# A change to a kernel

A Trainium2 kernel in raw Bass. Each change is traced through the code before it is run; then its result is given, and at the end why.

## The inputs

From the reference program:

~~~python
D_MODEL = 1024
BATCH = 1
SEQ = 512
DEPTH = 1
N_MEM = 256
POOL_WIDTH = D_MODEL
POOL_WINDOWS = (2, 4, 8, 16)
POOL_GROUPS = len(POOL_WINDOWS)
POOL_GROUP_DIM = POOL_WIDTH // POOL_GROUPS
LRU_WIDTH = D_MODEL
LRU_HEADS = 8
LRU_HEAD_DIM = LRU_WIDTH // LRU_HEADS
LRU_CONV = 4
LRU_C = 8.0
SCONV_WIDTH = D_MODEL
SCONV_K = 3
N_BRANCH = 3
SPLIT_POINTS = (POOL_WIDTH,
                POOL_WIDTH + LRU_WIDTH,
                POOL_WIDTH + LRU_WIDTH + SCONV_WIDTH,
                POOL_WIDTH + LRU_WIDTH + 2 * SCONV_WIDTH,
                POOL_WIDTH + LRU_WIDTH + 3 * SCONV_WIDTH)
IN_COLS = POOL_WIDTH + LRU_WIDTH + 3 * SCONV_WIDTH + N_BRANCH * D_MODEL
X_HEADS = 4
X_HEAD_DIM = D_MODEL // X_HEADS
D_FF = -(-8 * D_MODEL // (3 * 256)) * 256
ALPHA = (2 * DEPTH) ** 0.25
BETA = (8 * DEPTH) ** -0.25
LN_EPS = 1e-5
kernel_name = "hybrid_pool_rglru_shortconv_deepnorm"
~~~

The reference program's inputs, by name, type and shape:

~~~text
x: float32 [1, 512, 1024]
mem: float32 [1, 256, 1024]
w_in: float32 [1, 1024, 8192]
b_in: float32 [1, 8192]
pool_w: float32 [1, 4, 256, 256]
pool_scale: float32 [1, 1024]
lru_conv_w: float32 [1, 4, 1024]
lru_conv_b: float32 [1, 1024]
lru_w_r: float32 [1, 8, 128, 128]
lru_b_r: float32 [1, 1024]
lru_w_i: float32 [1, 8, 128, 128]
lru_b_i: float32 [1, 1024]
lru_lambda: float32 [1, 1024]
lru_w_out: float32 [1, 1024, 1024]
sconv_w: float32 [1, 3, 1024]
sconv_w_out: float32 [1, 1024, 1024]
w_mix_out: float32 [1, 1024, 1024]
xa_w_q: float32 [1, 1024, 1024]
xa_w_k: float32 [1, 1024, 1024]
xa_w_v: float32 [1, 1024, 1024]
xa_w_o: float32 [1, 1024, 1024]
ffn_w_gate: float32 [1, 1024, 2816]
ffn_w_up: float32 [1, 1024, 2816]
ffn_w_down: float32 [1, 2816, 1024]
ln_g: float32 [1, 3, 1024]
ln_b: float32 [1, 3, 1024]
~~~

## The kernel

This version passes the check below. Parts that the changes do not touch are left out, as marked.

~~~python
from contextlib import ExitStack
import concourse.bass as bass
from concourse import mybir
ALU = mybir.AluOpType
ACT = mybir.ActivationFunctionType
AX = mybir.AxisListType
F32 = mybir.dt.float32
F32R = mybir.dt.float32r
P = 128
SPLIT_SLOTS = 4
RAW_SLOTS = 2
LOOKAHEAD = SPLIT_SLOTS - 1
# ... lines 13 to 23 left out
    def __init__(self, sem, credit=0):
        self.sem, self.credit = sem, credit
    def done(self, n):
        return n + (1 + self.credit)
def hybrid_layer(nc, x, mem, w_in, b_in, pool_w, pool_scale, lru_conv_w, lru_conv_b, lru_w_r, lru_b_r,
                 lru_w_i, lru_b_i, lru_lambda, lru_w_out, sconv_w, sconv_w_out, w_mix_out, xa_w_q,
                 xa_w_k, xa_w_v, xa_w_o, ffn_w_gate, ffn_w_up, ffn_w_down, ln_g, ln_b, out):
    _, SEQ, D = x.shape
# ... lines 32 to 35 left out
    KT = D // P
# ... lines 37 to 47 left out
    A_BODY = len(A_ORDER)
    A_ITERS = GROUPS
    B_SET, B_SETS, B_OUTS = 7, 6, 8
    Y_SETS = (B_SETS, B_SETS + 1)
    Y_FIRST = B_SET * B_SETS + B_OUTS
    B_STEPS = Y_FIRST + 2 * B_SET
    F_FIRST, F_SET, F_SETS = 4, 7, (HT - 2) // 2
# ... lines 55 to 57 left out
    B0 = A0 + A_BODY * A_ITERS
# ... lines 59 to 63 left out
    G_FIRST, G_SET, G_SETS, G_GROUP = 8, 7, 2, 8
    G_PLAIN = HT - G_GROUP
    STEPS = G0 + G_PLAIN + G_SET * G_SETS
    with ExitStack() as ctx:
        def sb(name, shape, dt=F32, where=ctx):
            return where.enter_context(nc.sbuf_tensor(name, shape, dt))
        def signal(name, credit=0):
            return Signal(ctx.enter_context(nc.semaphore(name)), credit)
# ... lines 72 to 102 left out
        with ExitStack() as scope:
            sb("to_xb", [P, 48], F32, scope)
            xb = sb("xb", [P, 4, 4, 256], F32R, scope)
        act32 = sb("act32", [P, KT, SEQ])
        sb("past_xb", [P, 64])
        TILES = KT * SEQ
        with ExitStack() as scope:
# ... lines 110 to 128 left out
        with ExitStack() as scope:
# ... lines 130 to 132 left out
        with ExitStack() as scope:
            sb("to_rows", [P, 5 * TILES + 1024 + 3 * SEQ + 48], F32, scope)
            rows = sb("rows", [P, 2, P], F32, scope)
            tok1 = sb("tok1", [P, POOL_PAD], F32, scope)
        with ExitStack() as scope:
            sb("to_gates", [P, 2 * TILES], F32, scope)
            gates = sb("gates", [P, 2, KT, SEQ], F32, scope)
# ... lines 140 to 147 stand in the diff
            lru_l = sb("lru_l", [P, KT, SEQ], F32R, scope)
            cnv_l = sb("cnv_l", [P, KT, SEQ], F32R, scope)
        with ExitStack() as scope:
# ... lines 151 to 164 stand in the diff
            sb("to_memT", [P, T_AT + 16 - 4 * TILES - MT * D], F32, scope)
            memT_h = sb("memT_h", [P, KT, M], F32R, scope)
            memT_l = sb("memT_l", [P, KT, M], F32R, scope)
            pT_h = sb("pT_h", [P, MT, SEQ], F32R, scope)
            pT_l = sb("pT_l", [P, MT, SEQ], F32R, scope)
        with ExitStack() as scope:
# ... lines 171 to 175 left out
        with ExitStack() as scope:
# ... lines 177 to 191 left out
        with ExitStack() as scope:
# ... lines 193 to 197 left out
        ps = ctx.enter_context(nc.psum_tensor("ps", [P, 8, 512], F32))
        kept = nc.dram_tensor("kept", [2, KT - 2, P, SEQ], F32, kind="Internal").ap()
        x_in = [ctx.enter_context(nc.semaphore(f"x_in{t}")) for t in range(TT)]
        rows_in = ctx.enter_context(nc.semaphore("rows_in"))
        rows_in_act = ctx.enter_context(nc.semaphore("rows_in_act"))
        a_in = [ctx.enter_context(nc.semaphore(f"a_in{n}")) for n in range(8)]
        lru_kept = ctx.enter_context(nc.semaphore("lru_kept"))
        cnv_kept = ctx.enter_context(nc.semaphore("cnv_kept"))
        lru_back = ctx.enter_context(nc.semaphore("lru_back"))
        cnv_back = ctx.enter_context(nc.semaphore("cnv_back"))
        raw_in = [ctx.enter_context(nc.semaphore(f"raw_in{n}")) for n in range(RAW_SLOTS)]
        small_in = ctx.enter_context(nc.semaphore("small_in"))
        mem_in = ctx.enter_context(nc.semaphore("mem_in"))
        res_in = ctx.enter_context(nc.semaphore("res_in"))
        block_in = [ctx.enter_context(nc.semaphore(f"block_in{n}")) for n in range(6)]
        gate_in = [ctx.enter_context(nc.semaphore(f"gate_in{n}")) for n in range(6)]
        gb_in = ctx.enter_context(nc.semaphore("gb_in"))
        stored = ctx.enter_context(nc.semaphore("stored"))
        down_added = [ctx.enter_context(nc.semaphore(f"down_added{n}")) for n in range(3)]
        down_in = [ctx.enter_context(nc.semaphore(f"down_in{n}")) for n in range(8)]
        consts = signal("consts")
        ident_set = signal("ident_set")
        iv_done = signal("iv_done", 2)
        weights_used = signal("weights_used", SPLIT_SLOTS)
# ... lines 222 to 246 left out
        b_chain = signal("b_chain")
# ... lines 248 to 261 left out
        w_lo = signal("w_lo", SPLIT_SLOTS)
# ... lines 263 to 282 left out
        bs_sum = signal("bs_sum")
        bc_sum = signal("bc_sum")
        g0_used = signal("g0_used")
        br_lo = signal("br_lo")
        out_mul = signal("out_mul")
        out_add = signal("out_add")
# ... lines 289 to 319 left out
        FIRST = {"A": A0, "B": B0, "C": C0, "D": D0, "E": E0, "F": F0, "G": G0}
# ... lines 321 to 335 left out
        def w_at(phase, s):
            n = FIRST[phase] + s
            if 2 <= n < B0:
                return 48 if A_ORDER[n % A_BODY][:-1] in ("lru", "pool", "b") else 0
            if B0 + Y_FIRST <= n < C0:
# ... lines 341 to 348 left out
        def w_slot(w, phase, s, size=1024):
            at = w_at(phase, s)
            return w[:, ring(phase, s), at:at + size]
# ... lines 352 to 358 stand in the diff
        yt_of = (yt1f[:, 1], ytf[:, 1], ytf[:, 3], ytf[:, 5])
        def quarter(n):
            return raw[:, n // 2, n % 2 * 1024:(n % 2 + 1) * 1024].rearrange("p (k n) -> p k n", k=4)
        def a_step(i, name):
            return A_BODY * i + A_ORDER.index(name)
# ... lines 364 to 367 left out
        def as_at(i, n):
            return as_sum.done(4 * i + (1, 3, 2, 4).index(n))
# ... lines 370 to 372 left out
        def a_src(i, name):
            if name in ("pool_w", "ri"):
                half = ("pool_w", "ri").index(name)
                return raw[:, 1, 512 * half:512 * half + 512].rearrange("p (k n) -> p k n", k=2)
            return {"lru0": quarter(0), "lru1": quarter(1), "pool0": quarter(2), "pool1": quarter(3),
                    "b0": quarter(0), "b1": quarter(1), "P5": quarter(3), "P1": wx[:, W11], "P6": wx[:, W11],
# ... lines 379 to 383 left out
                return as_sum.sem, as_at(i, {"P5": 1, "P6": 2, "P7": 3, "P3": 4}[name])
# ... lines 385 to 396 left out
        A_POOL, A_CHAIN, A_D = 2, 4, 5
        def ri_bank(i, l, g):
            return A_POOL + g if l == 0 else m_bank(i) + 1 - g
# ... lines 400 to 410 stand in the diff
            return B_OUTS // 4 if s >= B_SETS else 0
        def b11_in(s):
            return gate_in[s % 2], 16 * (s // 2 + 1 + outs_between(s))
        def b21_in(s):
            return gate_in[2], 16 * (s + 1 + outs_between(s))
        def b12_in(s):
            return gate_in[3], 16 * (s + 1 + outs_between(s))
        def b22_in(s):
            return gate_in[4 + s % 2], 16 * (s // 2 + 1)
        def out_quarter(c):
            return c % 4 if c >= 4 else (0, 2, 1, 3)[c]
        def out_in(c):
            q = out_quarter(c)
            return gate_in[q], 16 * ((3, 3, 6, 6)[q] + c // 4 + 1)
        def b_step(s, product):
            if s == Y_SETS[0]:
                return Y_FIRST + "P1 P5 P6 P2 P7 - P4 P3".split().index(product)
            if s == Y_SETS[1]:
                return Y_FIRST + (5 if product == "P1" else 8 + "P6 P5 P7 P2 P4 P3".split().index(product))
            if product == "P1":
                return 0 if s == 0 else 1 + B_SET * (s - 1) + 4
            return 1 + B_SET * s + "P5 P6 P2 P7 P1 P4 P3".split().index(product)
        def out_step_no(c):
            return 1 + B_SET * (B_SETS - 1) + 4 if c == 0 else B_SET * B_SETS + c
        def b_used(s, product):
            return weights_used.done(B0 + b_step(s, product))
        def out_used(c):
            return weights_used.done(B0 + out_step_no(c))
        def bs_at(s, n):
            return bs_sum.done(4 * s + (1, 3, 2, 4).index(n))
        def bc_at(s, name):
            order = ("C11", "C22", "C12") if s < Y_SETS[1] else ("C22", "C11", "C12")
            return bc_sum.done(3 * s + order.index(name))
        def y_at(s, name):
            order = ("C11", "C22", "C21", "C12") if s < Y_SETS[1] else ("C22", "C11", "C21", "C12")
            return KT + 4 * (s - B_SETS) + order.index(name)
        def y_part(row, tok):
            return tuple(b[:, 4 * row:4 * row + 4, tok * 256:(tok + 1) * 256] for b in (cnv_h, cnv_l))
        def y_tiles(b, s, row, tok):
# ... lines 450 to 456 stand in the diff
            f = 4 * (s % 2) + 2 * row
            return gates[:, (1, 0, 1)[s // 2], f:f + 2, tok * 256:(tok + 1) * 256]
        def ba_bank(s):
            return (0, 3)[s % 2] if s < B_SETS else (6, 1)[s % 2]
        def bb_bank(s):
            return (1, 4)[s % 2] if s < B_SETS else (7, 2)[s % 2]
        def bd_bank(s):
            return (2, 5)[s % 2] if s < B_SETS else (0, 3)[s % 2]
# ... lines 465 to 472 left out
        def a11(s):
            return quarter(0)
        def a12(s):
            return quarter(1) if s % 2 == 0 else blocked(gb[:, 1, :])
        def a21(s):
            return quarter(2)
        def a22(s):
            return quarter(3) if s % 2 == 0 else blocked(gb[:, 0, :])
# ... lines 481 to 488 left out
        def f_step(s, product):
            if product == "P1":
                return F_FIRST if s == 0 else F_FIRST + 1 + F_SET * (s - 1) + 4
            order = "P2 P6 P5 P7 P1 P4 P3" if s < F_SETS - 1 else "P6 P5 P7 P2 P4 P3"
            return F_FIRST + 1 + F_SET * s + order.split().index(product)
# ... lines 494 to 497 left out
        def c_at(s, name):
            order = ("C11", "C22", "C12") if s < F_SETS - 1 else ("C22", "C11", "C12")
            return c_sum.done(3 * s + order.index(name))
# ... lines 501 to 521 left out
        def gp_step(s, product):
            if product == "P1":
                return G_FIRST if s == 0 else G_FIRST + 1 + G_SET * (s - 1) + 4
            order = "P2 P6 P5 P7 P1 P4 P3" if s < G_SETS - 1 else "P6 P5 P7 P2 P4 P3"
# ... lines 526 to 530 left out
        def gc_at(s, name):
            order = ("C11", "C22", "C12") if s < G_SETS - 1 else ("C22", "C11", "C12")
# ... lines 533 to 555 left out
            return gw_sum.sem, gw_at(s, {"P5": 1, "P6": 2, "P7": 3, "P3": 4}[product])
# ... lines 557 to 593 left out
        def _(sp):
# ... lines 595 to 648 left out
                sp.wait_ge(w_lo.sem, a_low(i, "P5"))
                sp.wait_ge(as_sum.sem, as_at(i, 2))
                a_load(quarter(3), "pool", i + 1, 1, a_in[3])
                sp.wait_ge(w_lo.sem, a_low(i, "P7"))
# ... lines 653 to 659 left out
                sp.wait_ge(w_lo.sem, a_low(i, "P4"))
# ... lines 661 to 663 left out
                sp.wait_ge(w_lo.sem, a_low(i, "P3"))
# ... lines 665 to 668 left out
            def out_load(c):
                sp.dma_start(quarter(out_quarter(c)), cols(lru_w_out, c // 2 * COLS)[:, c % 2 * 4:c % 2 * 4 + 4, :]).then_inc(
                    out_in(c)[0], 16)
            def y_load(dst, s, row, half, sem):
                src = cols(sconv_w_out, (s - B_SETS) * 2 * COLS + row * COLS)[:, 4 * half:4 * half + 4, :]
                sp.dma_start(dst, src).then_inc(sem, 16)
            last = A_ITERS - 1
            sp.wait_ge(w_lo.sem, a_low(last, "P5"))
# ... lines 677 to 679 left out
            gate_load(b21(0), 0, 1, 0, b21_in(0)[0])
# ... lines 681 to 684 left out
            for s in range(1, B_SETS):
                sp.wait_ge(w_lo.sem, w_lo.done(B0 + b_step(s - 1, "P5")))
                sp.wait_ge(bs_sum.sem, bs_at(s - 1, 2))
                gate_load(b11(s), s, 0, 0, b11_in(s)[0])
                if s == 1:
                    sp.wait_ge(weights_used.sem, weights_used.done(B0 - 1))
                else:
                    sp.wait_ge(w_lo.sem, w_lo.done(B0 + b_step(s - 2, "P4")))
                gate_load(b22(s), s, 1, 1, b22_in(s)[0])
                sp.wait_ge(w_lo.sem, w_lo.done(B0 + b_step(s - 1, "P7")))
                gate_load(b21(s), s, 1, 0, b21_in(s)[0])
                sp.wait_ge(w_lo.sem, w_lo.done(B0 + b_step(s - 1, "P3")))
                gate_load(b12(s), s, 0, 1, b12_in(s)[0])
            sp.wait_ge(bs_sum.sem, bs_at(B_SETS - 1, 2))
            out_load(0)
            sp.wait_ge(w_lo.sem, w_lo.done(B0 + b_step(B_SETS - 1, "P7")))
            out_load(1)
            sp.wait_ge(bs_sum.sem, bs_at(B_SETS - 1, 4))
            out_load(2)
            sp.wait_ge(w_lo.sem, w_lo.done(B0 + b_step(B_SETS - 1, "P3")))
            out_load(3)
            for n in range(4, B_OUTS):
                before = [m for m in range(n) if out_quarter(m) == out_quarter(n)][-1]
                sp.wait_ge(w_lo.sem, w_lo.done(B0 + out_step_no(before)))
                out_load(n)
            s = Y_SETS[0]
            sp.wait_ge(w_lo.sem, w_lo.done(B0 + b_step(B_SETS - 2, "P4")))
            y_load(b22(s), s, 1, 1, b22_in(s)[0])
            sp.wait_ge(w_lo.sem, w_lo.done(B0 + out_step_no(4)))
            y_load(b11(s), s, 0, 0, b11_in(s)[0])
            sp.wait_ge(w_lo.sem, w_lo.done(B0 + out_step_no(6)))
            y_load(b21(s), s, 1, 0, b21_in(s)[0])
# ... lines 717 to 733 stand in the diff
                for n, w in enumerate((xa_w_k, xa_w_v, xa_w_q)):
                    load("D", 0, 3 * h + n, (col_slot(3 * h + n), cols(w, h * HD)))
            for n in range(KT // 2):
# ... lines 737 to 759 left out
                sp.wait_ge(w_lo.sem, w_lo.done(F0 + f_step(s - 2, "P4")))
# ... lines 761 to 766 left out
            sp.wait_ge(w_lo.sem, w_lo.done(F0 + f_step(F_SETS - 2, "P4")))
# ... lines 768 to 789 left out
            sp.wait_ge(w_lo.sem, w_lo.done(G0 + gp_step(1, "P7")))
# ... lines 791 to 800 left out
        def _(pool):
# ... lines 802 to 810 left out
            pool.wait_ge(weights_used.sem, a_used(A_ITERS - 1, "ri"))
            pool.dma_start(lru_f[:, 0:KT - 2, :], kept[0].rearrange("j p s -> p j s")).then_inc(lru_back, 16)
            pool.wait_ge(cnv_kept, 16 * (A_ITERS - 1))
# ... lines 814 to 820 stand in the diff
            pool.dma_start(xnat[:], x[0].rearrange("(t p) d -> p t d", p=P)).then_inc(res_in, 16)
            def load_gb(n):
                pool.dma_start(gb[:, 0, :], ln_g[0, n:n + 1, :].broadcast_to([P, D])).then_inc(gb_in, 16)
# ... lines 824 to 827 left out
            pool.wait_ge(w_lo.sem, w_lo.done(G0 + gp_step(0, "P7")))
            pool.wait_ge(w_lo.sem, w_lo.done(G0 + gp_step(0, "P4")))
            load_gb(2)
            def add_part(s, name, row, tok):
                pool.wait_ge(gc_sum.sem, gc_at(s, name))
                pool.dma_start(x_out(s, row, tok), two(kept_sums(s)[name]),
                               accum_op=ALU.add).then_inc(added(s, name)[0], 16)
            pool.wait_ge(plain_kept.sem, plain_kept.done(7))
            add_part(0, "C11", 0, 0)
            add_part(0, "C22", 1, 1)
            add_part(0, "C12", 0, 1)
            add_part(1, "C22", 1, 1)
            add_part(1, "C11", 0, 0)
            add_part(1, "C12", 0, 1)
        @block.tensor
        def _(pe):
# ... lines 844 to 995 left out
            def gate_1(s):
                if s >= 2:
                    pe.wait_ge(gate_full.sem, gate_at(s - 2, "C21"))
                product("B", b_step(s, "P1"), ba_bank(s), x_part(0, 0), True)
            def out_half(c):
# ... lines 1001 to 1005 left out
                if c == 2:
                    pe.wait_ge(bc_sum.sem, bc_at(B_SETS - 2, "C11"))
                    pe.wait_ge(gate_full.sem, gate_at(B_SETS - 2, "C21"))
                if c == 4:
                    pe.wait_ge(bc_sum.sem, bc_at(B_SETS - 2, "C12"))
                    pe.wait_ge(gate_full.sem, gate_at(B_SETS - 1, "C21"))
                if c == 6:
                    pe.wait_ge(bc_sum.sem, bc_at(B_SETS - 1, "C12"))
# ... lines 1014 to 1025 left out
            for s in range(B_SETS):
# ... lines 1027 to 1029 left out
                elif s >= 2:
                    pe.wait_ge(bc_sum.sem, bc_at(s - 2, "C12"))
                product("B", b_step(s, "P5"), bd_bank(s), BT1, True)
                pe.wait_ge(b_chain.sem, b_chain.done(3 * s))
                product("B", b_step(s, "P6"), ba_bank(s), BT2, False)
                if s >= 2:
                    pe.wait_ge(bc_sum.sem, bc_at(s - 2, "C11"))
                product("B", b_step(s, "P2"), bb_bank(s), x_part(1, 0), True)
                pe.wait_ge(b_chain.sem, b_chain.done(3 * s + 1))
# ... lines 1039 to 1043 left out
                pe.wait_ge(b_chain.sem, b_chain.done(3 * s + 2))
                product("B", b_step(s, "P4"), ba_bank(s), BT4, False)
                pe.wait_ge(bc_sum.sem, bc_at(s, "C22"))
# ... lines 1047 to 1051 left out
            pe.wait_ge(out_mul.sem, out_mul.done(1))
            product("B", b_step(s, "P1"), ba_bank(s), y_part(0, 0), True)
            pe.wait_ge(yt_lo.sem, yt_lo.done(0))
            pe.wait_ge(out_mul.sem, out_mul.done(3))
            product("B", b_step(s, "P5"), bd_bank(s), YT1, True)
            pe.wait_ge(yt_lo.sem, yt_lo.done(1))
            pe.wait_ge(b_chain.sem, b_chain.done(3 * s))
# ... lines 1059 to 1061 left out
            pe.wait_ge(b_chain.sem, b_chain.done(3 * s + 1))
# ... lines 1063 to 1065 left out
            pe.wait_ge(b_chain.sem, b_chain.done(3 * s + 2))
            product("B", b_step(s, "P4"), ba_bank(s), YT4, False)
            pe.wait_ge(bc_sum.sem, bc_at(s, "C22"))
            product("B", b_step(s, "P3"), bd_bank(s), y_part(1, 1), False)
            s = Y_SETS[1]
            pe.wait_ge(b_chain.sem, b_chain.done(3 * s))
            product("B", b_step(s, "P6"), ba_bank(s), YT2, False)
            pe.wait_ge(out_mul.sem, out_mul.done(5))
            product("B", b_step(s, "P5"), bd_bank(s), YT1, True)
            pe.wait_ge(b_chain.sem, b_chain.done(3 * s + 1))
            product("B", b_step(s, "P7"), ba_bank(s), YT3, False)
            product("B", b_step(s, "P2"), bb_bank(s), y_part(1, 0), True)
            pe.wait_ge(b_chain.sem, b_chain.done(3 * s + 2))
            product("B", b_step(s, "P4"), ba_bank(s), YT4, False)
            pe.wait_ge(bc_sum.sem, bc_at(s, "C22"))
            product("B", b_step(s, "P3"), bd_bank(s), y_part(1, 1), False)
            pe.wait_ge(mem_in, 16)
            pe.wait_ge(out_mul.sem, out_mul.done(y_at(Y_SETS[0], "C21")))
# ... lines 1084 to 1095 left out
            def k_ready(phase, it, s, stage):
                weights_ready(phase, it, g_step(s) if phase == "G" else s)
                pe.wait_ge(st_lo.sem, st_lo.done(stage))
# ... lines 1099 to 1127 left out
            for k in range(4):
                k_ready("C", 0, k, k)
                for t in range(TT):
                    if k == 0 and t == 0:
                        pe.wait_ge(bc_sum.sem, bc_at(Y_SETS[0], "C12"))
                        pe.wait_ge(out_mul.sem, out_mul.done(y_at(Y_SETS[1], "C21")))
                    if k == 0 and t == 1:
                        pe.wait_ge(bc_sum.sem, bc_at(Y_SETS[1], "C12"))
# ... lines 1136 to 1247 left out
            def product_1(s):
                if s >= 2:
                    if s % 2 == 0:
                        pe.wait_ge(silu_full.sem, silu_at(s - 2, "C21"))
# ... lines 1252 to 1254 left out
            def product_2(s):
                if s >= 2:
                    pe.wait_ge(c_sum.sem, c_at(s - 2, "C11"))
# ... lines 1258 to 1262 left out
            for s in range(F_SETS):
# ... lines 1264 to 1273 left out
                    pe.wait_ge(c_sum.sem, c_at(s - 2, "C12"))
# ... lines 1275 to 1287 left out
                pe.wait_ge(c_sum.sem, c_at(s, "C22"))
# ... lines 1289 to 1300 left out
            for t in (2, 0, 3, 1):
                if t == 0:
                    pe.wait_ge(c_sum.sem, c_at(F_SETS - 2, "C12"))
                    pe.wait_ge(silu_full.sem, silu_at(F_SETS - 2, "C21"))
# ... lines 1305 to 1326 left out
            for s in range(G_SETS):
# ... lines 1328 to 1350 left out
                pe.wait_ge(gc_sum.sem, gc_at(s, "C22"))
# ... lines 1352 to 1355 left out
            for t in (0, 3, 1, 2):
                if t == 0:
                    pe.wait_ge(gx_add.sem, gx_at(0, "C21"))
                if t == 3:
                    pe.wait_ge(plain_kept.sem, plain_kept.done(7))
                if t == 1:
                    pe.wait_ge(gc_sum.sem, gc_at(0, "C12"))
                    pe.wait_ge(gx_add.sem, gx_at(1, "C21"))
                if t == 2:
                    pe.wait_ge(gc_sum.sem, gc_at(1, "C12"))
# ... lines 1366 to 1372 left out
        def _(act):
# ... lines 1374 to 1398 left out
            def stage(source_ready, src, n, slot):
                source_ready()
                nc.scalar.activation(st_h[:, slot, :], src, ACT.Copy).then_inc(st_hi.sem, 1)
            def stage_c(k):
                stage(lambda: act.wait_ge(out_add.sem, out_add.done(y_at(Y_SETS[k // 4], "C12"))),
                      act32[:, k, :], k, k % SPLIT_SLOTS)
            def stage_e(k):
                stage(lambda: act.wait_ge(ot_full.sem, ot_full.done(k)), act32[:, k, :], k, k % SPLIT_SLOTS)
# ... lines 1407 to 1471 left out
            def gate_high(s, product):
# ... lines 1473 to 1479 left out
                elif product == "P5":
                    w_high("B", n, bs1(s), (bs_sum.sem, bs_at(s, 1)))
                elif product == "P6":
                    w_high("B", n, b11(s), (bs_sum.sem, bs_at(s, 2)))
                elif product == "P7":
                    w_high("B", n, b21(s), (bs_sum.sem, bs_at(s, 3)))
                else:
                    w_high("B", n, b12(s), (bs_sum.sem, bs_at(s, 4)))
# ... lines 1488 to 1595 left out
            def keep_b(s, product, dst):
                act.wait_ge(weights_used.sem, b_used(s, product))
                nc.scalar.activation(dst[:], ps[:, ba_bank(s), :], ACT.Copy).then_inc(b_chain.sem, 1)
# ... lines 1599 to 1603 left out
            def gate_of(s, name, row, tok):
                act.wait_ge(bc_sum.sem, bc_at(s, name))
                gate_sigmoid(s, row, tok, gate_c(s, row, tok))
            def gate_21(s):
                act.wait_ge(weights_used.sem, b_used(s, "P4"))
# ... lines 1609 to 1630 left out
            for s in range(B_SETS):
                final, nxt = s == B_SETS - 1, s + 1
# ... lines 1633 to 1638 left out
                if s:
                    act.wait_ge(bc_sum.sem, bc_at(s - 1, "C12"))
# ... lines 1641 to 1646 left out
                if s:
                    act.wait_ge(bc_sum.sem, bc_at(s - 1, "C22"))
# ... lines 1649 to 1654 left out
                else:
                    gate_high(nxt, "P5")
                    act.wait_ge(bc_sum.sem, bc_at(s, "C11"))
                    keep_b(nxt, "P1", bp1)
                    gate_high(nxt, "P6")
                gate_of(s, "C11", 0, 0)
# ... lines 1661 to 1665 left out
                gate_of(s, "C22", 1, 1)
# ... lines 1667 to 1669 left out
                    gate_high(nxt, "P7")
            gate_of(B_SETS - 1, "C12", 0, 1)
            def yt_high(n, dst):
                act.wait_ge(yt_sum.sem, yt_sum.done((0, 2, 1, 3)[n]))
# ... lines 1674 to 1679 stand in the diff
            out_high(5)
            yt_high(0, YT1)
            out_high(6)
# ... lines 1683 to 1686 left out
            s, t = Y_SETS
            for product in ("P1", "P5", "P6", "P2"):
                gate_high(s, product)
            keep_y(s, "P1", "C11")
# ... lines 1691 to 1695 left out
            keep_y(s, "P7", "C22")
            gate_high(t, "P6")
            keep_y(t, "P1", "C11")
# ... lines 1699 to 1704 left out
            keep_y(t, "P7", "C22")
            split("C", 0, -3)
            stage_c(0)
            stage_c(1)
# ... lines 1709 to 1715 stand in the diff
                split("C", 0, s)
                stage_c(s + LOOKAHEAD)
            deviation(0, 0, 0)
# ... lines 1719 to 1824 left out
            def silu_of(s, name, row, tok):
                act.wait_ge(c_sum.sem, c_at(s, name))
                nc.scalar.activation(gate_part(row, tok), gate_part(row, tok), ACT.Silu).then_inc(silu_full.sem, 1)
            def keep_q(s):
                if s:
                    act.wait_ge(c_sum.sem, c_at(s - 1, "C12"))
                keep_chain(s, "P6", q_sum, a_bank(s))
            def keep_r(s):
                if s:
                    act.wait_ge(c_sum.sem, c_at(s - 1, "C22"))
                keep_chain(s, "P7", r_sum, a_bank(s))
            for s in range(F_SETS - 1):
# ... lines 1837 to 1851 left out
                act.wait_ge(c_sum.sem, c_at(s, "C11"))
# ... lines 1853 to 1856 left out
                    act.wait_ge(weights_used.sem, f_used(s, "P4"))
# ... lines 1858 to 1873 left out
            act.wait_ge(w_lo.sem, w_lo.done(F0 + f_step(final, "P3")))
# ... lines 1875 to 1886 left out
            def gx_high(name):
                if name[0] == "T":
                    act.wait_ge(gx_sum.sem, gx_sum.done(("T1", "T3", "T2", "T4").index(name)))
# ... lines 1890 to 1926 left out
            act.wait_ge(*added(0, "C22"))
# ... lines 1928 to 1933 left out
        def _(dve):
# ... lines 1935 to 1952 left out
            def stage(src, n, slot):
                dve.wait_ge(st_hi.sem, st_hi.done(n))
                nc.vector.tensor_tensor(st_l[:, slot, :], src, st_h[:, slot, :].bitcast(F32),
                                        ALU.subtract).then_inc(st_lo.sem, 1)
            def layer_norm(n, t, bank, meanwhile=None):
# ... lines 1958 to 1965 left out
                if n == 2 and t == 0:
                    dve.wait_ge(gx_add.sem, gx_at(G_SETS - 1, "C21"))
# ... lines 1968 to 2113 left out
            def a_sum_1(i):
# ... lines 2115 to 2117 left out
                nc.vector.tensor_tensor(quarter(3), wx[:, W21], wx[:, W22], ALU.add).then_inc(as_sum.sem, 1)
# ... lines 2119 to 2122 left out
            def a_sum_2(i):
                dve.wait_ge(as_sum.sem, as_at(i, 3))
                dve.wait_ge(w_lo.sem, a_low(i, "P1"))
                nc.vector.tensor_tensor(wx[:, W11], quarter(3), wx[:, W11], ALU.subtract).then_inc(as_sum.sem, 1)
# ... lines 2127 to 2145 left out
                dve.wait_ge(weights_used.sem, a_used(i, "P4"))
# ... lines 2147 to 2153 left out
                dve.wait_ge(weights_used.sem, a_used(i, "P3"))
# ... lines 2155 to 2182 left out
            def gate_low(s, product):
                w_low("B", b_step(s, product), {"P1": b11, "P6": b11, "P5": bs1, "P2": b12, "P3": b12, "P7": b21,
                                                "P4": b22}[product](s))
# ... lines 2186 to 2192 stand in the diff
                    dve.wait_ge(w_lo.sem, w_lo.done(B0 + b_step(s - 1, "P6")))
                else:
                    dve.wait_ge(w_lo.sem, a_low(A_ITERS - 1, "b1"))
                dve.wait_ge(*b21_in(s))
                dve.wait_ge(*b22_in(s))
                nc.vector.tensor_tensor(bs1(s), b21(s), b22(s), ALU.add).then_inc(bs_sum.sem, 1)
            def gate_sum_3(s):
                dve.wait_ge(bs_sum.sem, bs_at(s, 1))
                dve.wait_ge(*b11_in(s))
                nc.vector.tensor_tensor(b21(s), b11(s), b21(s), ALU.subtract).then_inc(bs_sum.sem, 1)
            def gate_sum_2(s):
                dve.wait_ge(bs_sum.sem, bs_at(s, 3))
                dve.wait_ge(w_lo.sem, w_lo.done(B0 + b_step(s, "P1")))
                nc.vector.tensor_tensor(b11(s), bs1(s), b11(s), ALU.subtract).then_inc(bs_sum.sem, 1)
            def gate_sum_4(s):
                dve.wait_ge(bs_sum.sem, bs_at(s, 2))
                dve.wait_ge(w_lo.sem, w_lo.done(B0 + b_step(s, "P2")))
                nc.vector.tensor_tensor(b12(s), b12(s), b11(s), ALU.subtract).then_inc(bs_sum.sem, 1)
# ... lines 2211 to 2318 left out
            def gate_11(s):
# ... lines 2320 to 2325 left out
                dve.wait_ge(weights_used.sem, b_used(s, "P2"))
                dve.wait_ge(b_chain.sem, b_chain.done(3 * s))
                nc.vector.tensor_tensor(gate_c(s, 0, 0), two(ps[:, bb_bank(s), :]), two(bp1[:]),
                                        ALU.add).then_inc(bc_sum.sem, 1)
            def gate_22(s):
                dve.wait_ge(weights_used.sem, b_used(s, "P5"))
                dve.wait_ge(b_chain.sem, b_chain.done(3 * s + 2))
                nc.vector.tensor_tensor(gate_c(s, 1, 1), two(ps[:, bd_bank(s), :]), two(br[:]),
                                        ALU.add).then_inc(bc_sum.sem, 1)
            def gate_12(s):
                dve.wait_ge(weights_used.sem, b_used(s, "P3"))
                dve.wait_ge(b_chain.sem, b_chain.done(3 * s + 1))
                nc.vector.tensor_tensor(gate_c(s, 0, 1), two(ps[:, bd_bank(s), :]), two(bq[:]),
                                        ALU.add).then_inc(bc_sum.sem, 1)
            def use_g0(s, name, row, tok):
# ... lines 2341 to 2343 left out
                nc.vector.tensor_tensor(y, y, gate_c(s, row, tok), ALU.mult).then_inc(g0_used.sem, 1)
            def merge(u):
                branch = u // 4
                dve.wait_ge(weights_used.sem, out_used(2 * u + 1))
                for l in range(2):
                    g = gates[:, branch, 2 * (u % 4) + l, :]
                    nc.vector.tensor_tensor(g, g, ps[:, out_banks(u)[l], :], ALU.mult).then_inc(out_mul.sem, 1)
                for l in range(2):
                    f = 2 * (u % 4) + l
                    dve.wait_ge(out_mul.sem, out_mul.done(2 * u + l))
                    nc.vector.tensor_tensor(act32[:, f, :], act32[:, f, :], gates[:, branch, f, :],
                                            ALU.add).then_inc(out_add.sem, 1)
# ... lines 2356 to 2360 left out
            for s in range(B_SETS):
# ... lines 2362 to 2380 left out
                else:
# ... lines 2382 to 2394 left out
                    elif s == 3:
                        use_g0(0, "C12", 0, 1)
                        use_g0(1, "C11", 0, 0)
                    gate_low(nxt, "P2")
                    if s == 2:
                        use_g0(0, "C22", 1, 1)
                    elif s == 3:
                        use_g0(1, "C21", 1, 0)
                    elif s == 4:
                        use_g0(1, "C22", 1, 1)
# ... lines 2405 to 2412 left out
            def y_block(row, tok):
                return cnv_f[:, 4 * row:4 * row + 4, tok * 256:(tok + 1) * 256]
            def yt_sums():
                dve.wait_ge(cnv_back, 16)
                dve.wait_ge(out_step.sem, out_step.done(KT - 1))
                dve.wait_ge(weights_used.sem, b_used(B_SETS - 1, "P3"))
# ... lines 2419 to 2428 left out
            def y_sum(s, name, bank):
                kept_ = y_kept(s, name)
                nc.vector.tensor_tensor(kept_, ps[:, bank, :], kept_, ALU.add).then_inc(bc_sum.sem, 1)
            def y_gated(s, name, row, tok):
                g, kept_ = y_tiles(gates[:, 1], s, row, tok), y_kept(s, name)
                dve.wait_ge(bc_sum.sem, bc_at(s, name))
                nc.vector.tensor_tensor(g, g, two(kept_), ALU.mult).then_inc(out_mul.sem, 1)
            def y_add(s, name, row, tok):
                y = y_tiles(act32, s, row, tok)
                dve.wait_ge(out_mul.sem, out_mul.done(y_at(s, name)))
                nc.vector.tensor_tensor(y, y, y_tiles(gates[:, 1], s, row, tok), ALU.add).then_inc(out_add.sem, 1)
            def y_11(s):
# ... lines 2441 to 2465 stand in the diff
            dve.wait_ge(yt_sum.sem, yt_sum.done(3))
            for n in range(KT // 2):
                branch_low(1, n)
# ... lines 2469 to 2476 left out
            gate_sum_1(s)
            gate_sum_3(s)
            gate_low(s, "P1")
            gate_sum_2(s)
# ... lines 2481 to 2519 stand in the diff
                stage(act32[:, k, :], k, k % SPLIT_SLOTS)
            layer_norm(0, 0, 0)
            layer_norm(0, 1, 2)
# ... lines 2523 to 2549 left out
            def weighed(h):
                for d in range(2):
                    dve.wait_ge(pv_full.sem, pv_full.done(2 * h + d))
                    nc.vector.tensor_copy(act32[:, 2 * h + d, :], ps[:, d, :]).then_inc(ot_full.sem, 1)
# ... lines 2554 to 2627 left out
            def gated_free(s, name):
                if s == 0:
                    dve.wait_ge(h_full.sem, h_full.done(1))
                elif s % 2 == 0:
                    dve.wait_ge(h_full.sem, h_full.done(2 + 4 * (s // 2 - 1) + ("C11", "C22", "C21", "C12").index(name)))
# ... lines 2633 to 2640 left out
                dve.wait_ge(weights_used.sem, f_used(s, "P5"))
# ... lines 2642 to 2646 left out
                dve.wait_ge(weights_used.sem, f_used(s, "P3"))
# ... lines 2648 to 2650 left out
            def h_of(s, name, row, tok):
# ... lines 2652 to 2654 left out
                nc.vector.tensor_tensor(part, part, gate_part(row, tok), ALU.mult).then_inc(h_full.sem, 1)
            def h_21(s):
                dve.wait_ge(weights_used.sem, f_used(s, "P4"))
                dve.wait_ge(silu_full.sem, silu_at(s - 1, "C21"))
# ... lines 2659 to 2732 left out
            def gx_low(name):
                h_, l_ = gx_form(name)
                dve.wait_ge(gx_hi.sem, gx_hi.done(GX.index(name)))
# ... lines 2736 to 2783 left out
            def down_c(s, name, product, bank):
                dve.wait_ge(weights_used.sem, gp_used(s, product))
                dve.wait_ge(g_chain.sem, g_chain.done(3 * s + ("C11", "C12", "C22").index(name)))
# ... lines 2787 to 2796 left out
                dve.wait_ge(weights_used.sem, gp_used(s, "P4"))
# ... lines 2798 to 2870 left out
~~~

## The check

Each version is built for the chip and then run in the instruction-level simulator with its race detector on. The run must end, and the outputs must be finite and agree with the reference within bounds. A version can fail by a data race, a semaphore race, a deadlock, NaN or inf, wrong values, a read of memory that it has not written, or a refusal by the build. The simulator fills memory that was never written with NaN and refuses most reads of bytes that still belong to an earlier tile.

## Change 1, to the kernel above

~~~diff
--- before.py
+++ after.py
@@ -140,8 +140,10 @@
             sb("to_x0", [P, 8], F32, scope)
             x0 = sb("x0", [P, 4, 256], F32, scope)
             bp1, bq, br = (sb(name, [P, SEQ], F32, scope) for name in ("bp1", "bq", "br"))
-            sb("to_ta", [P, 40], F32, scope)
-            ta = sb("ta", [P, 4, 4, 256], F32R, scope)
+            sb("to_t1", [P, 56], F32, scope)
+            t1 = sb("t1", [P, 2, 4, 256], F32R, scope)
+            sb("to_t2", [P, 48], F32, scope)
+            t2 = sb("t2", [P, 2, 4, 256], F32R, scope)
             tb = sb("tb", [P, 4, 4, 256], F32R, scope)
         T_AT = 4 * TILES + 1024 + 3 * SEQ + 48
         with ExitStack() as scope:
@@ -151,14 +153,19 @@
             sb("to_lru_h", [P, T_AT + 16], F32, scope)
             lru_h = sb("lru_h", [P, KT, SEQ], F32R, scope)
             cnv_h = sb("cnv_h", [P, KT, SEQ], F32R, scope)
+            sb("to_par", [P, 64], F32, scope)
             par = sb("par", [P, DECAY_EXP + 1, KT], F32, scope)
             corr = sb("corr", [P, GROUPS, POOL_PAD], F32, scope)
             inv_win = sb("inv_win", [P, GROUPS], F32, scope)
             soft = sb("soft", [P, 8, KT], F32, scope)
         with ExitStack() as scope:
             sb("to_y", [P, T_AT + 16], F32, scope)
-            y22 = sb("y22", [P, 4, 256], F32, scope)
-            y_p1, y_q, y_r = (sb(name, [P, 2, SEQ], F32, scope) for name in ("y_p1", "y_q", "y_r"))
+            y22, y12 = (sb(name, [P, 4, 256], F32, scope) for name in ("y22", "y12"))
+            y_r = sb("y_r", [P, 2, SEQ], F32, scope)
+        with ExitStack() as scope:
+            ys1 = sb("ys1", [P, 4, 256], F32, scope)
+            sb("to_y21", [P, 4 * TILES + 8 + 1024], F32, scope)
+            y21 = sb("y21", [P, 4, 256], F32, scope)
         with ExitStack() as scope:
             sb("to_mem", [P, 4 * TILES], F32, scope)
             mem_nat = sb("mem_nat", [P, MT, D], F32, scope)
@@ -352,7 +359,7 @@
         def x_part(row, tok):
             return tuple(b[:, 4 * row:4 * row + 4, tok * 256:(tok + 1) * 256] for b in (xT_h, xT_l))
         TF11, TF21, TF12, TF22 = range(4)
-        BT1, BT2 = (ta[:, 0], ta[:, 1]), (ta[:, 2], ta[:, 3])
+        BT1, BT2 = (t1[:, 0], t1[:, 1]), (t2[:, 0], t2[:, 1])
         BT3, BT4 = (tb[:, 0], tb[:, 1]), (tb[:, 2], tb[:, 3])
         YT1, YT2 = (yt1[:, 0], yt1[:, 1]), (yt[:, 0], yt[:, 1])
         YT3, YT4 = (yt[:, 2], yt[:, 3]), (yt[:, 4], yt[:, 5])
@@ -400,11 +407,11 @@
         def b11(s):
             return quarter(s % 2)
         def bs1(s):
-            return quarter(1 - s % 2)
+            return quarter(1 - s % 2) if s < Y_SETS[1] else ys1[:]
         def b21(s):
-            return quarter(2)
+            return quarter(2) if s < Y_SETS[1] else y21[:]
         def b12(s):
-            return quarter(3)
+            return quarter(3) if s < Y_SETS[1] else y12[:]
         def b22(s):
             return x0[:] if s % 2 == 0 else xq[:, 0:4, 256:512] if s < B_SETS else y22[:]
         def outs_between(s):
@@ -450,7 +457,9 @@
             f = 4 * (s - B_SETS) + 2 * row
             return b[:, f:f + 2, tok * 256:(tok + 1) * 256]
         def y_kept(s, name):
-            return {"C11": y_p1, "C12": y_q, "C22": y_r}[name][:, s - B_SETS, :]
+            if name == "C22":
+                return y_r[:, s - B_SETS, :]
+            return gates[:, 0, KT // 2 + 2 * (s - B_SETS) + ("C11", "C12").index(name), :]
         def gate_at(s, name):
             return gate_full.done(8 * s + 2 * ("C11", "C21", "C22", "C12").index(name) + 1)
         def gate_c(s, row, tok):
@@ -717,17 +726,16 @@
             sp.wait_ge(w_lo.sem, w_lo.done(B0 + out_step_no(7)))
             y_load(b12(s), s, 0, 1, b12_in(s)[0])
             s = Y_SETS[1]
+            sp.wait_ge(bc_sum.sem, bc_at(B_SETS - 1, "C12"))
+            y_load(b21(s), s, 1, 0, b21_in(s)[0])
             sp.wait_ge(w_lo.sem, w_lo.done(B0 + b_step(s - 1, "P5")))
             sp.wait_ge(bs_sum.sem, bs_at(s - 1, 2))
             y_load(b11(s), s, 0, 0, b11_in(s)[0])
-            sp.wait_ge(weights_used.sem, out_used(B_OUTS - 1))
+            sp.wait_ge(weights_used.sem, out_used(B_OUTS - 2))
             y_load(b22(s), s, 1, 1, b22_in(s)[0])
-            sp.wait_ge(w_lo.sem, w_lo.done(B0 + b_step(s - 1, "P7")))
-            y_load(b21(s), s, 1, 0, b21_in(s)[0])
-            sp.wait_ge(w_lo.sem, w_lo.done(B0 + b_step(s - 1, "P3")))
             y_load(b12(s), s, 0, 1, b12_in(s)[0])
             sp.wait_ge(bs_sum.sem, bs_at(s, 4))
-            sp.wait_ge(w_lo.sem, w_lo.done(B0 + b_step(s, "P5")))
+            sp.wait_ge(w_lo.sem, w_lo.done(B0 + b_step(s, "P6")))
             for n in range(KT // 2):
                 load("C", 0, n, (row_slot(n), k_rows(w_mix_out, 2 * n)))
             for h in range(HEADS):
@@ -814,7 +822,7 @@
             pool.wait_ge(w_lo.sem, a_low(A_ITERS - 1, "P3"))
             pool.dma_start(cnv_f[:, 0:KT - 2, :], kept[1].rearrange("j p s -> p j s")).then_inc(cnv_back, 16)
             pool.wait_ge(bc_sum.sem, bc_at(B_SETS - 1, "C12"))
-            pool.wait_ge(w_lo.sem, w_lo.done(B0 + b_step(Y_SETS[0], "P4")))
+            pool.wait_ge(w_lo.sem, w_lo.done(B0 + b_step(Y_SETS[1], "P7")))
             pool.dma_start(mem_nat[:], mem[0].rearrange("(t p) d -> p t d", p=P)).then_inc(mem_in, 16)
             pool.wait_ge(weights_used.sem, weights_used.done(C0 - 1))
             pool.wait_ge(out_add.sem, out_add.done(KT - 1))
@@ -1674,6 +1682,7 @@
                 nc.scalar.activation(dst[0], yt_of[n], ACT.Copy).then_inc(yt_hi.sem, 1)
             def keep_y(s, product, name):
                 act.wait_ge(weights_used.sem, b_used(s, product))
+                act.wait_ge(out_add.sem, out_add.done((5, 7)[s - B_SETS]))
                 nc.scalar.activation(y_kept(s, name), ps[:, ba_bank(s), :], ACT.Copy).then_inc(b_chain.sem, 1)
             for n in range(KT // 2):
                 branch_high(1, n)
@@ -1709,7 +1718,7 @@
             split("C", 0, -2)
             stage_c(2)
             split("C", 0, -1)
-            act.wait_ge(out_mul.sem, out_mul.done(y_at(Y_SETS[1], "C12")))
+            act.wait_ge(out_mul.sem, out_mul.done(y_at(Y_SETS[1], "C22")))
             for t in range(MT):
                 turned(8 + 2 * t, t, 4 + 2 * t, memT_h, P)
             for s in range(5):
@@ -2186,7 +2195,9 @@
             def out_low(c):
                 w_low("B", out_step_no(c), quarter(out_quarter(c)))
             def gate_sum_1(s):
-                if s == Y_SETS[0]:
+                if s == Y_SETS[1]:
+                    dve.wait_ge(weights_used.sem, out_used(B_OUTS - 2))
+                elif s == Y_SETS[0]:
                     dve.wait_ge(w_lo.sem, w_lo.done(B0 + out_step_no(5)))
                 elif s:
                     dve.wait_ge(bs_sum.sem, bs_at(s - 1, 4))
@@ -2441,25 +2452,23 @@
                 dve.wait_ge(weights_used.sem, b_used(s, "P2"))
                 dve.wait_ge(b_chain.sem, b_chain.done(3 * s))
                 y_sum(s, "C11", bb_bank(s))
-                y_gated(s, "C11", 0, 0)
-                y_add(s, "C11", 0, 0)
             def y_22(s):
                 dve.wait_ge(weights_used.sem, b_used(s, "P5"))
                 dve.wait_ge(b_chain.sem, b_chain.done(3 * s + 2))
                 y_sum(s, "C22", bd_bank(s))
-                y_gated(s, "C22", 1, 1)
-                y_add(s, "C22", 1, 1)
+            def y_12(s):
+                dve.wait_ge(weights_used.sem, b_used(s, "P3"))
+                dve.wait_ge(b_chain.sem, b_chain.done(3 * s + 1))
+                y_sum(s, "C12", bd_bank(s))
             def y_21(s):
                 g = y_tiles(gates[:, 1], s, 1, 0)
                 dve.wait_ge(weights_used.sem, b_used(s, "P4"))
                 nc.vector.tensor_tensor(g, g, two(ps[:, ba_bank(s), :]), ALU.mult).then_inc(out_mul.sem, 1)
                 y_add(s, "C21", 1, 0)
-            def y_12(s):
-                dve.wait_ge(weights_used.sem, b_used(s, "P3"))
-                dve.wait_ge(b_chain.sem, b_chain.done(3 * s + 1))
-                y_sum(s, "C12", bd_bank(s))
-                y_gated(s, "C12", 0, 1)
-                y_add(s, "C12", 0, 1)
+            def y_into(s, name):
+                row, tok = {"C11": (0, 0), "C22": (1, 1), "C12": (0, 1)}[name]
+                y_gated(s, name, row, tok)
+                y_add(s, name, row, tok)
             s, t = Y_SETS
             yt_sums()
             out_low(5)
@@ -2481,39 +2490,46 @@
             gate_low(s, "P5")
             merge(2)
             gate_low(s, "P6")
+            gate_sum_1(t)
+            gate_sum_3(t)
             gate_low(s, "P2")
             gate_sum_4(s)
             merge(3)
             gate_low(s, "P7")
             gate_low(t, "P1")
-            gate_sum_1(t)
-            gate_sum_3(t)
+            gate_sum_2(t)
             gate_low(s, "P4")
-            gate_sum_2(t)
+            y_11(s)
             gate_low(s, "P3")
-            y_11(s)
+            y_22(s)
+            y_into(s, "C11")
             gate_low(t, "P6")
-            y_22(s)
+            y_into(s, "C22")
             gate_low(t, "P5")
+            y_21(s)
             gate_low(t, "P7")
-            y_21(s)
             gate_low(t, "P2")
             gate_sum_4(t)
             y_12(s)
+            y_into(s, "C12")
             gate_low(t, "P4")
             gate_low(t, "P3")
             y_22(t)
             split("C", 0, -3)
             stage(act32[:, 0, :], 0, 0)
+            stage(act32[:, 1, :], 1, 1)
+            y_into(t, "C22")
             y_11(t)
-            stage(act32[:, 1, :], 1, 1)
             split("C", 0, -2)
-            y_21(t)
             stage(act32[:, 2, :], 2, 2)
             split("C", 0, -1)
             y_12(t)
             for t in range(MT):
                 turned(8 + 2 * t, t, 4 + 2 * t, memT_h, memT_l)
+            t = Y_SETS[1]
+            y_into(t, "C11")
+            y_21(t)
+            y_into(t, "C12")
             for s in range(5):
                 split("C", 0, s)
                 k = s + LOOKAHEAD
~~~

### Trace

1. Hunks in order.
   - `ta` is split into `t1`, `t2`, with pads of 56 and 48 words.
   - A 64-word `to_par` is added. `y22`, `y12`, `y_r` replace `y22`, `y_p1`, `y_q`, `y_r`. A new scope holds `ys1` and `y21`.
   - BT1, BT2 point at `t1`, `t2`.
   - `bs1`, `b21`, `b12` move to `ys1`, `y21`, `y12` for set 7.
   - `y_kept` puts C11 and C12 into `gates[:, 0, 4..7]`.
   - SP reorders the set 7 loads; C loads wait on P6, not P5.
   - Pool's `mem_nat` load waits on P7 of set 7.
   - `keep_y` gains an `out_add` wait.
   - ACT's wait before `turned` drops from C12 to C22.
   - `gate_sum_1` gets a branch for set 7.
   - DVE's y helpers are split, and the set 6/7 sequence is reordered.

2. Constants: KT = 8, SEQ = 512, TILES = 4096 words per partition (T below), B_SETS = 6, Y_SETS = (6, 7), B_OUTS = 8. T_AT = 4T + 1024 + 1536 + 48 = 4T + 2608. The scopes are siblings opened after `past_xb`, each closed before the next, so they share one base.

3. Offsets of the gates scope. `gates` covers 2T to 4T, and `x0` starts at 4T + 8. `bp1` is at 4T + 1032, `bq` at 4T + 1544, and `br` at 4T + 2056 to 2568. `t1` starts at 4T + 2568 + 56 = 4T + 2624 and is 2048 long. `lru_h` stands at T_AT + 16 = 4T + 2624, the same start as `t1`.

4. Offsets of the new names. `y22` also begins at T_AT + 16 = 4T + 2624 and ends at 4T + 3648; `y12` ends at 4T + 4672 and `y_r` at 4T + 5696. In the other scope `ys1` takes words 0 to 1024, then `sb("to_y21", [P, 4 * TILES + 8 + 1024], F32, scope)` is added after it. So `y21` begins at 1024 + 4T + 1032 = 4T + 2056 and ends at 4T + 3080. Had `ys1` not preceded the pad, it would begin at 4T + 1032, on `bp1`.

5. Do `y21` and `y22` collide? Words 4T + 2624 to 4T + 3080 belong to both, 456 words in every partition. Both serve set 7: `b21(7)` is `y21[:]`, and `b22(7)` (7 is odd and not below B_SETS) is `y22[:]`. They are alive together, since `gate_sum_1(7)` adds `b21(s), b22(s)`.

6. Are the two DMA writes ordered? SP waits for `bc_at(B_SETS - 1, "C12")` and issues `y_load(b21(s), s, 1, 0, ...)` on gate_in[2]. It then waits for w_lo of set 6's P5, for `bs_at(6, 2)`, and for `out_used(B_OUTS - 2)`, before `y_load(b22(s), s, 1, 1, ...)` on gate_in[5]. None of these waits descends from the completion of the `y21` load: the first wait on its count is in `gate_sum_1(7)`, which also needs the `y22` load. The Trainium skill's DMA page says two DMAs through one engine or queue are not ordered in completion, and that only the full semaphore count shows that the data has landed. Two unordered writes of 456 words per partition follow.

7. Does the `y21` load also meet earlier owners? `br`'s last gate read gives C22 of set 5, before C12 in `bc_at`, and DVE is FIFO, so `br` closes. `t1` in set 5 is read by P5, whose `weights_used` is awaited by `gate_22`; that closes too. `lru_h` is the remaining owner of 4T + 2624 upward. Out steps 6 and 7 start only after the same `bc_at(5, "C12")`, so the load would run beside them; their operand lines are left out, and no verdict rests on them.

8. Signal counts on DVE: does `bs_sum` keep its order? `bs_at(s, n)` is 4s + (1, 3, 2, 4).index(n) + 1. After sums 1, 3 and 2 of set 6 the value is 24 + 3 = 27. The new sequence next runs `gate_sum_1(t)`, giving 28, then `gate_sum_3(t)`, which waits for `bs_at(7, 1)` = 29. The missing increment is `gate_sum_4(s)`, which stands later on the same DVE queue, after `gate_low(s, "P2")`. DVE is in order, so it stops here for ever. The old line `dve.wait_ge(bs_sum.sem, bs_at(s - 1, 4))` belonged to an order in which the fourth sum came first; the new branch drops it, but the numbering was left alone.

9. Which is met first? DVE reaches `gate_sum_3(7)` only after `gate_sum_1(7)` has waited on `b21_in(7)` and `b22_in(7)`. Both loads have therefore been issued and landed before the stall. SP's P5 wait is met by `gate_low(s, "P5")`, earlier on DVE, and `bs_at(6, 2)` = 27 is met too. The overlapping writes come before the hang.

10. `y_kept` in gates: set 6 uses `gates[:, 0, 4]` and 5, set 7 uses 6 and 7. `merge(2)` and `merge(3)` last use these pairs, and their adds are `out_add` indices 4, 5 and 6, 7. `keep_y` waits for index 5 or 7, matching. That suspicion closes.

11. Orders of the other counts. DVE lows run P5, P6, P2, P7, P1(7), P4, P3, then P6, P5, P7, P2, P4, P3 of set 7, agreeing with `b_step`. `bc_sum` gets C11, C22, C12 for set 6 and C22, C11, C12 for set 7, agreeing with `bc_at`. `out_mul` gets C11, C22, C21, C12, then C22, C11, C21, C12, agreeing with `y_at`.

12. `memT_h` spans 4T + 2624 to 4T + 4672, over `y22` and `y12`. ACT's wait on C22's `out_mul` follows set 7's P4 and P3 lows in DVE's FIFO, so those reads are over. `memT_l` covers `y_r`, last read by `y_into(t, "C22")`, whose read DVE itself waits for in `y_add`, on C22's `out_mul`, before `turned`. C loads wait for set 7's P6 and `bs_at(7, 4)`, covering `b11(7)`, the only raw quarter set 7 still reads.

13. Two faults stand. The overlap of `y21` with `y22` gives unordered DMA writes on every schedule and is met before DVE stops; the `bs_sum` numbering would then hang DVE at 28 against 29. The forecast is a data race, with a hang as the next most likely report.

Verdict before the run: it fails with a data race (chance of passing: 2 in 100).

### Result

The version failed with a data race.

~~~text
RaceCondition: Single-core race (core 0)
WRITE(y21) without proper synchronization with prior op READ(lru_h) which is PE instruction #2571, but this WRITE is only synchronized with PE instructions through #2556. The current op is SDMA packets on HWDGE queue of SP (qSPDynamicHW) engines 0,1,2,3,4,5,6,7,8,9,10,11,12,13,14,15 (#101 on engine 0).
Prior Instruction I-3262 :  PE Matmult out=[dt.float32@ps_set+1536:[[4096, 128], [1, 512]]] in=[dt.float32r@lru_h_set:[[4096, 128], [1, 512]], dt.float32r@wl_set+2304:[[4352, 128], [1, 128]]] start_tensor_calc=False stop_tensor_calc=False tile_size=(128, 128) tile_position=(0, 0) 
Current Instruction I-242 :  SP DMACopy wait:S[bc_sum]>=18 out=[dt.float32@y21_set:[[1024, 128], [256, 4], [1, 256]]] in=[dt.float32@in_sconv_w_out_set+768:[[1024, 128], [131072, 4], [1, 256]]] queue=qSPDynamicHW mode=Copy oob_is_err=True cce_op=AluOpType.bypass single_packet=False ant_dge_precooked=True  update:S[gate_in2]+=16
~~~

## Trying a fix

Steps 4 and 7 found the address and owner: `y21` ends at 4T + 3080, over `lru_h`, and the write, which waits for `S[bc_sum]>=18`, C12 of set 5, is synchronized with PE only through #2556, not reader #2571. The pad must omit the 1024 words of `ys1`. Step 8's numbering and two shared load semaphores also need repair.

~~~diff
--- before.py
+++ after.py
@@ -165,5 +165,5 @@
         with ExitStack() as scope:
             ys1 = sb("ys1", [P, 4, 256], F32, scope)
-            sb("to_y21", [P, 4 * TILES + 8 + 1024], F32, scope)
+            sb("to_y21", [P, 4 * TILES + 8], F32, scope)
             y21 = sb("y21", [P, 4, 256], F32, scope)
         with ExitStack() as scope:
@@ -445,4 +445,7 @@
             return weights_used.done(B0 + out_step_no(c))
         def bs_at(s, n):
+            if s >= B_SETS:
+                order = ((0, 1), (0, 3), (0, 2), (1, 1), (1, 3), (0, 4), (1, 2), (1, 4))
+                return bs_sum.done(4 * B_SETS + order.index((s - B_SETS, n)))
             return bs_sum.done(4 * s + (1, 3, 2, 4).index(n))
         def bc_at(s, name):
@@ -728,4 +731,5 @@
             s = Y_SETS[1]
             sp.wait_ge(bc_sum.sem, bc_at(B_SETS - 1, "C12"))
+            sp.wait_ge(bs_sum.sem, bs_at(s - 1, 1))
             y_load(b21(s), s, 1, 0, b21_in(s)[0])
             sp.wait_ge(w_lo.sem, w_lo.done(B0 + b_step(s - 1, "P5")))
@@ -734,4 +738,5 @@
             sp.wait_ge(weights_used.sem, out_used(B_OUTS - 2))
             y_load(b22(s), s, 1, 1, b22_in(s)[0])
+            sp.wait_ge(w_lo.sem, w_lo.done(B0 + b_step(s - 1, "P2")))
             y_load(b12(s), s, 0, 1, b12_in(s)[0])
             sp.wait_ge(bs_sum.sem, bs_at(s, 4))
~~~

`y21` now covers exactly `bp1` and `bq`, whose last read gives `bc_sum` 18. The new `bs_at` order matches DVE: set 7's sums 1 and 3 are 28 and 29, set 6's fourth is 30. Set 7's increments on gate_in[2] and gate_in[3] now follow set 6's landed loads. Both new SP waits depend only on loads already issued, so no cycle is seen. Left-out reads of `lru_l` and `lru_h` by out step 7 remain the risk. Chance of passing: 80 in 100.

The patched version passed the check.

The pass confirms the four hunks together; none ran alone, and the patched version was not run on a chip. The pad and the numbering are cures. The two SP waits cure the shared counts but give up earliness: `b21(7)` now loads after set 6's first sum, and `b12(7)` after set 6's P2 low. That this low follows the landing of `b12(6)` likely holds, but rests on left-out lines.

## Why change 1 failed

The deciding rule, that conflicting accesses to the same bytes must be ordered, comes from the message; the addresses come from the code. Before the change `b21(7)` was `quarter(2)`, a part of `raw`, so its load did not touch `lru_h`.

Two further rules apply. A wait for a count must use the order in which the engine makes the increments, which `bs_at` no longer did. And where the increments are equal, as the loads' 16 are here, one that a wait does not count is safe only when it is ordered after that wait or after the increments it counted. The loads of `b21(6)` and `b21(7)` share `gate_in[2]` (144 and 160), those of `b12(6)` and `b12(7)` share `gate_in[3]`, with the same targets, and SP waited for nothing that followed the first load's landing.

On a chip the DMA would overwrite an operand that PE still reads, so harm is possible; not run.

The trace in hindsight. Steps 4 and 7 decided it. The pair argued in step 6, `y21` against `y22`, is a real overlap of 456 words but not the reported one; with `y21` ending at 4T + 2056 it is gone too. The result settles step 7's open doubt, which rested on left-out operands.

Step 13's "Two faults stand" is false by the code: sharing `gate_in[2]` and `gate_in[3]` between unordered loads is a further one. The Trainium skill's DMA page warns that two DMAs in flight on one semaphore can satisfy a wait early. No run showed this fault.

Step 8's hang, 28 against 29, is sound but was not run either; the patched version renumbers `bs_at`.

To carry over. When a buffer is laid over others with pad tensors, add up every earlier tensor in its own scope, then check the load's wait against the last read and the last write of each tensor at those addresses. When a load is moved earlier, also check who else increments its semaphore.
